# A change to a kernel

A Trainium2 kernel in Tile. Each change is traced through the code before it is run; then its result is given, and at the end why.

## The inputs

From the reference program:

~~~python
D_MODEL = 1024
BATCH = 1
SEQ = 256
DEPTH = 1
MEM_LEN = 256
HEAD_DIM = 64
LRU_WIDTH = D_MODEL // 2
LRU_BLOCKS = 8
LRU_BLOCK_W = LRU_WIDTH // LRU_BLOCKS
CONV_W = 4
LRU_C = 8.0
MOBA_HEADS = 4
MOBA_WIDTH = MOBA_HEADS * HEAD_DIM
MOBA_BLOCK = 256
MOBA_TOPK = 3
Q_CHUNK = 128
MEM_HEADS = 4
MEM_WIDTH = MEM_HEADS * HEAD_DIM
MIX_WIDTH = LRU_WIDTH + MOBA_WIDTH + MEM_WIDTH
IN_WIDTH = 2 * LRU_WIDTH + 3 * MOBA_WIDTH + MEM_WIDTH
D_FF = ((8 * D_MODEL // 3 + 127) // 128) * 128
NORM_EPS = 1e-6
DEPTH_2 = 2
CONV_DIM = 512
CONV_WIDTH = 3
NSA_HEADS = 8
NSA_GROUPS = 2
HEADS_PER_GROUP = NSA_HEADS // NSA_GROUPS
ROT_DIM = HEAD_DIM // 4
ROPE_THETA = 500000.0
CMP_BLOCK = 32
CMP_STRIDE = 16
CMP_HIDDEN = 256
SLC_BLOCK = 64
N_SELECT = 16
WINDOW = 512
MEM_HEAD_DIM = 128
D_FF_2 = 2816
Q_BLOCK = 128
EPS = 1e-6
NEG = -1e30
BIG = 1e30
MIX_IN = 3 * CONV_DIM + NSA_HEADS * HEAD_DIM + 6 * NSA_GROUPS * HEAD_DIM + 3 * NSA_HEADS + MEM_HEADS * MEM_HEAD_DIM + 3 * D_MODEL
def setup_inputs(seed=0):
    out = dict(first_inputs(seed))
    for name, value in second_inputs(seed + 1).items():
        if name != "x":
            out[name + "_2"] = value
    return out
def setup_inputs(seed=0):
    import zlib
    import numpy as np
    out = dict(_drawn_inputs(seed))
    spreads = {}
    factors = {'ffn1_norm': 3.093,
     'mix_norm': 3.153,
     'mem_norm': 8.0,
     'lru_a_b': 55.08,
     'lru_x_b': 46.236,
     'moba_q_norm': 8.0,
     'moba_k_norm': 8.0,
     'mem_q_norm': 8.0,
     'mem_k_norm': 8.0,
     'ffn2_norm': 10.843,
     'mem_norm_2': 39.869,
     'cmp_pos_k_2': 64.0,
     'cmp_k_b1_2': 200.0,
     'cmp_v_b1_2': 200.0,
     'lru_conv_b': 4.967,
     'ffn1_norm_pre_2': 38.467,
     'ffn1_norm_post_2': 55.275,
     'mix_norm_post_2': 30.786,
     'cmp_pos_v_2': 8.0,
     'cmp_k_w1_2': 8.0,
     'cmp_k_w2_2': 8.0,
     'cmp_v_w1_2': 8.0,
     'cmp_v_w2_2': 8.0,
     'w_branch_nsa_2': 6.361,
     'ffn2_norm_pre_2': 44.349,
     'ffn2_norm_post_2': 64.0,
     'conv_w_2': 4.635,
     'w_branch_conv_2': 4.719}
    for name, (base, spread) in spreads.items():
        noise = np.random.default_rng([zlib.crc32(name.encode()), seed]).standard_normal(out[name].shape)
        drawn = base * np.exp(spread * noise) if base else spread * noise
        out[name] = __import__('jax').numpy.asarray(drawn.astype(out[name].dtype))
    for name, factor in factors.items():
        out[name] = (out[name] * factor).astype(out[name].dtype)
    return out
~~~

## The kernel

This version passes the check below. Parts that the changes do not touch are left out, as marked.

~~~python
import math
from types import SimpleNamespace
from contextlib import ExitStack
import numpy as np
import concourse.bass as bass
import concourse.tile as tile
from concourse import mybir
from concourse._compat import with_exitstack
F32 = mybir.dt.float32
FR = mybir.dt.float32r
I32 = mybir.dt.int32
AF = mybir.ActivationFunctionType
ALU = mybir.AluOpType
AX = mybir.AxisListType.X
PS = bass.MemoryType.PSUM
MUL, ADD, SUB, MAX = ALU.mult, ALU.add, ALU.subtract, ALU.max
S, D, NG = 256, 1024, 11
EPS = 1e-6
GK = math.sqrt(2.0 / math.pi)
# ... lines 20 to 29 stand in the diff
        s.wp = e(tc.tile_pool(name="wp", bufs=8))
        s.wfp = e(tc.tile_pool(name="wfp", bufs=5))
        s.xp = e(tc.tile_pool(name="xp", bufs=2))
        s.tp = e(tc.tile_pool(name="tp", bufs=4))
        s.ps = e(tc.tile_pool(name="ps", bufs=2, space=PS))
    def small(s, name, n=1, bufs=None):
        return s.tp.tile([128, n], F32, name=name, bufs=bufs)
    def tr_bank(s):
        return s.ps.tile([128, 4, 128], F32, name="tr")
    def pin(s):
        return s.ps.tile([128, 512], F32, name="pin")
    def acc(s):
        return s.ps.tile([128, 512], F32, name="acc", bufs=4)
    def transposes(s, src, n):
        p, idn = s.tr_bank(), s.idn
        if src.dtype == FR:
            p, idn = p.bitcast(FR), s.idr
        for j in range(n):
            s.nc.tensor.transpose(p[:, j], src[:, j * 128:(j + 1) * 128], idn)
        return p
    def split(s, h, l, src):
        s.nc.scalar.activation(h, src, AF.Copy)
        s.nc.vector.tensor_tensor(l, src, h.bitcast(F32), op=SUB)
    def rsq(s, ss, n, w=1, scale=None):
        v = s.small(f"rv{w}", w)
# ... lines 55 to 57 left out
        return r
    def times(s, a, c, name):
        o = s.small(name)
        s.nc.vector.tensor_scalar(o, a, float(c), None, op0=MUL)
        return o
    def bcast_row(s, row):
        g = s.gp.tile([128, D], F32, name="G")
        s.nc.sync.dma_start(g, bass.AP(tensor=row.tensor, offset=row.offset, ap=[[0, 128], [1, D]]))
        return g
    def wload(s, src, n=1024):
        wf = s.wfp.tile([128, 1024], F32, name="wf")
        s.nc.sync.dma_start(wf[:, :n], src)
        return wf
    def halves(s, src, n=1024, pool=None):
        out = []
        pool = pool or s.wp
        for i in range(2):
            wf = s.wload(src[:, i * n:i * n + n], n)
            h = pool.tile([128, 1024], FR, name="wh")
            l = pool.tile([128, 1024], FR, name="wl")
            s.split(h[:, :n], l[:, :n], wf[:, :n])
            out.append((h, l))
        return out
    def mm3(s, p, ah, al, wh, wl, start, stop):
        mm = s.nc.tensor.matmul
# ... lines 83 to 88 stand in the diff
        s.idn = cp.tile([128, 128], F32, name="idn")
        with s.tc.tile_pool(name="jt", bufs=1) as jt:
            jp = jt.tile([128, 128], I32, name="jp")
            nc.gpsimd.iota(jp, pattern=[[1, 128]], base=0, channel_multiplier=-1)
            nc.vector.tensor_scalar(s.idn, jp, 0.0, None, op0=ALU.is_equal)
        s.mh = cp.tile([128, 16], F32, name="mh")
        nc.vector.memset(s.mh, -0.5)
        s.half = cp.tile([128, 1], F32, name="half")
        self = s
        def late():
            with s.tc.tile_pool(name="lt", bufs=1) as lp:
                consts(lp)
        def consts(lp):
            s.idr = cp.tile([128, 128], FR, name="idr")
            nc.scalar.activation(s.idr, s.idn, AF.Copy)
            jp = lp.tile([128, 256], I32, name="jp")
            nc.gpsimd.iota(jp, pattern=[[1, 256]], base=-128, channel_multiplier=-1)
            df = lp.tile([128, 256], F32, name="df")
            nc.vector.tensor_copy(df, jp)
            up = lp.tile([128, 256], F32, name="up")
            nc.vector.tensor_scalar(up, df, 0.0, -HUGE, op0=ALU.is_gt, op1=MUL)
            s.tri = cp.tile([128, 2, 128], FR, name="tri")
            for h in range(2):
                nc.scalar.activation(s.tri[:, h], up[:, 128:], AF.Copy)
            s.dist = cp.tile([128, 256], FR, name="dist")
# ... lines 114 to 162 left out
            s.gcol = cp.tile([128, 4], F32, name="gcol")
            nc.sync.dma_start(s.gcol, A["gcol"])
            s.gq8 = cp.tile([128, 2], F32, name="gq8")
            nc.vector.tensor_scalar(s.gq8, s.gcol[:, 0:4:2], 0.125, None, op0=MUL)
# ... lines 167 to 210 left out
    def prenorm(s, t, G, sp):
        nc = s.nc
        xh = s.xp.tile([128, 8, 128], FR, name="xh")
        xl = s.xp.tile([128, 8, 128], FR, name="xl")
        xg = sp.tile([128, D], F32, name="xg")
        for h in range(2):
            c = slice(h * 512, h * 512 + 512)
            nc.vector.tensor_tensor(xg[:, c], s.X[t][:, c], G[:, c], op=MUL)
            s.split(xh[:, h * 4:h * 4 + 4], xl[:, h * 4:h * 4 + 4], s.transposes(xg[:, c], 4))
# ... lines 220 to 222 left out
    def prenorm_first(s, g, w):
        nc = s.nc
        nc.scalar.activation(s.half, s.mh[:, :1], AF.Copy, scale=-1.0)
        gc = s.cp.tile([128, 8], F32, name="gc0")
        xh = [s.xp.tile([128, 4, 256], FR, name="xh") for _ in range(2)]
        xl = [s.xp.tile([128, 4, 256], FR, name="xl") for _ in range(2)]
        u = []
        for i in range(4):
            if i % 2 == 0:
                u += [(s.wp.tile([128, 1024], FR, name="wh"), s.wp.tile([128, 1024], FR, name="wl")) for _ in range(2)]
            xf = s.wload(s.A["xT"][:, i * 512:i * 512 + 512], 512)
# ... lines 234 to 237 left out
            for k in range(2):
                c = slice(k * 256, k * 256 + 256)
                j = i * 2 + k
                h, l = xh[j // 4][:, j % 4], xl[j // 4][:, j % 4]
                nc.scalar.activation(h, xf[:, c], AF.Copy, scale=gc[:, j:j + 1])
                nc.vector.scalar_tensor_tensor(l, xf[:, c], gc[:, j:j + 1], h.bitcast(F32), op0=MUL, op1=SUB)
            for k in range(2):
                c = slice(k * 512, k * 512 + 512)
                s.split(wh[:, c], wl[:, c], wf[:, c])
        xT = []
        for t in range(2):
# ... lines 249 to 252 left out
            xT.append((Turned(xh, t), Turned(xl, t), s.rsq(ss, D)))
        return xT, u
    def add_plain(s, t, acc, c):
        for n in range(2):
            d = slice(n * 512, n * 512 + 512)
            s.nc.vector.scalar_tensor_tensor(s.X[t][:, d], acc[n], c, s.X[t][:, d], op0=MUL, op1=ADD)
    def add_normed(s, t, acc, c, after, P, sp):
# ... lines 260 to 263 left out
        for n in range(2):
            d = slice(n * 512, n * 512 + 512)
            nc.scalar.activation(jk[:, d], acc[n], AF.Square, scale=c, accum_out=s2[:, n:n + 1])
# ... lines 267 to 271 left out
        nc.vector.tensor_scalar(f, r, c, float(after), op0=MUL, op1=MUL)
        for n in range(2):
            d = slice(n * 512, n * 512 + 512)
            nc.vector.scalar_tensor_tensor(s.X[t][:, d], y[:, d], f, s.X[t][:, d], op0=MUL, op1=ADD)
    def ffn(s, wi, wo, xT, post, sp, defer=3, hook=None, u0=None):
        nc = s.nc
        rh = Memo(lambda t: s.times(xT[t][2], 0.5, "rh"))
        acc, H, O, V = [None, None], {}, {}, {}
        def first(gs):
            us = [u0 if u0 and g == 0 else s.halves(wi[g, 0]) + s.halves(wi[g, 1]) for g in gs]
            todo = [(t, u, g) for u, g in zip(us, gs) for t in range(2)]
            for t, u, g in todo if u0 else sorted(todo, key=lambda a: a[0]):
                xh, xl, _ = xT[t]
                p = s.pin()
                for k in range(8):
                    wh, wl = u[k // 2]
                    c = slice((k % 2) * 512, (k % 2) * 512 + 512)
                    if g == 1 and k == 4:
                        xT[1]
                    s.mm3(p, xh[:, k], xl[:, k], wh[:, c], wl[:, c], k == 0, k == 7)
                th = sp.tile([128, 256], F32, name="th")
                nc.scalar.activation(th, p[:, :256], AF.Tanh, scale=rh[t])
                uu = sp.tile([128, 256], F32, name="uu")
                nc.vector.scalar_tensor_tensor(uu, th, 1.0, p[:, :256], op0=ADD, op1=MUL)
                vv = sp.tile([128, 256], F32, name="vv", bufs=4)
# ... lines 297 to 300 left out
        def turn(g):
            for t in range(2):
                q = s.transposes(V.pop((g, t)), 2)
                hh = sp.tile([128, 2, 128], FR, name=f"hh{t}", bufs=2 + t * defer)
                hl = sp.tile([128, 2, 128], FR, name=f"hl{t}", bufs=2 + t * defer)
                s.split(hh, hl, q[:, :2])
                H[g, t] = hh, hl
        def second(gs, t):
            if 0 in gs:
                acc[t] = [s.acc() for _ in range(2)]
            todo = [(g, j, n) for g in gs for j in range(2) for n in range(2)]
            for i, (g, j, n) in enumerate(todo if len(gs) == 1 else sorted(todo, key=lambda a: a[2])):
                if len(gs) > 1 and i == 9:
                    s.turn_next()
                hh, hl = H[g, t]
                wh, wl = O[g][j]
                c = slice(n * 512, n * 512 + 512)
                s.mm3(acc[t][n], hh[:, j], hl[:, j], wh[:, c], wl[:, c], g + j == 0, g == NG - 1 and j == 1)
# ... lines 319 to 331 left out
        for t in range(2):
            if t:
                second(range(NG - defer, NG), 1)
            c = s.small("c")
            nc.vector.tensor_tensor(c, rh[t], xT[t][2], op=MUL)
            post(t, acc[t], c)
    def mem_unit(s, src, g, tiles):
        nc = s.nc
        out = []
        for i in range(2):
            wf = s.wload(src[:, i * 1024:i * 1024 + 1024])
            h, l = tiles(i)
            for k in range(4):
                c = slice(k * 256, k * 256 + 256)
                j = i * 4 + k
                nc.scalar.activation(h[:, c], wf[:, c], AF.Copy, scale=g[:, j:j + 1])
                nc.vector.scalar_tensor_tensor(l[:, c], wf[:, c], g[:, j:j + 1], h[:, c].bitcast(F32), op0=MUL, op1=SUB)
            out.append((h, l))
        return out
    def mem_proj(s, mT, w):
        u = s.halves(w[0]) + s.halves(w[1])
        for t in range(2):
            p = s.pin()
            for k in range(8):
                wh, wl = u[k // 2]
                mh, ml = mT[k // 4]
# ... lines 358 to 363 stand in the diff
        for t in range(2):
            xh, xl, r = xT[t]
            for i, u in enumerate(us):
                p = s.pin()
                for k in range(8):
# ... lines 369 to 374 stand in the diff
        for t in range(2):
            xh, xl, r = xT[t]
            p = s.pin()
            for k in range(8):
# ... lines 379 to 384 stand in the diff
        for t in range(2):
            acc = [s.acc() for _ in range(2)]
            hh, hl = mT[t]
            for at, i in enumerate(order):
                for j in range(2):
                    if half and t == j == 0 and at in (1, 3):
                        half(at // 2)
                    if t and at * 2 + j == 5:
                        s.turn_next()
                    wh, wl = u[i][j]
                    k = 2 * i + j
                    for n in range(2):
                        c = slice(n * 512, n * 512 + 512)
                        s.mm3(acc[n], hh[:, k], hl[:, k], wh[:, c], wl[:, c],
                              i == order[0] and j == 0, i == order[-1] and j == 1)
            post(t, acc)
    def padded(s, mp, n, name):
        k = mp.tile([128, n, 2, 256], F32, name=name)
        s.nc.gpsimd.memset(k, 0.0)
        return k
    def pad_evac(s, k, t, src, scale=None):
        for h in range(2):
            o = slice(h * 64, h * 64 + 64)
            kw = {} if scale is None else dict(scale=scale[o])
# ... lines 409 to 414 stand in the diff
            nm = s.small("nm", 2)
            nc.vector.tensor_reduce(nm, sc, axis=AX, op=MAX, negate=True)
            P[i] = mp.tile([128, 2, W], F32, name="P", bufs=2)
            for h in range(2):
                nc.scalar.activation(P[i][:, h], sc[:, h], AF.Exp, bias=nm[:, h:h + 1], accum_out=sums[:, h:h + 1])
        def turn(i):
            n = items[i][0] // 64
            p = s.transposes(P.pop(i).rearrange("p h w -> p (h w)"), n)
            PT[i] = mp.tile([128, 4, 128], F32, name="PT", bufs=2)
            nc.vector.tensor_copy(PT[i][:, :n], p[:, :n])
        def product(i):
            items[i][3](PT.pop(i))
        for i in range(len(items) + lag[1]):
            for step, at in ((soft, i), (turn, i - lag[0]), (product, i - lag[1])):
                if 0 <= at < len(items):
                    step(at)
    def mix1(s, xT, mp):
        nc, A = s.nc, s.A
        gw = s.wload(A["gatew"]).rearrange("p (i c m) -> p i c m", i=2, c=4)
        tm = lambda: mp.tile([128, 512], F32, name="tm", bufs=4)
        kmT = s.padded(mp, 2, "kmT")
        vm = [mp.tile([128, 256], F32, name=f"vm{t}") for t in range(2)]
# ... lines 437 to 458 stand in the diff
                nc.scalar.activation(xb[:, c], LX[:, c, 1:257], AF.Identity, scale=w[:, 0:1], bias=w[:, 4:5])
                for j in range(1, 4):
                    nc.vector.scalar_tensor_tensor(xb[:, c], LX[:, c, 1 + j:257 + j], w[:, j:j + 1], xb[:, c],
                                                   op0=MUL, op1=ADD)
            tg = [mp.tile([128, 4, 256], F32, name=f"tg{i}") for i in range(2)]
            for i in range(2):
                for cc in range(2):
                    p = s.acc()
                    for c in range(2):
                        nc.tensor.matmul(p[:, c * 256:c * 256 + 256], gw[:, i, cc * 2 + c], xb[:, cc * 2 + c],
                                         start=True, stop=True)
                    for c in range(2):
                        nc.scalar.activation(tg[i][:, cc * 2 + c], p[:, c * 256:c * 256 + 256], AF.Tanh, scale=0.5,
                                             bias=s.hb[:, cc * 2 + c, i:i + 1])
            a = mp.tile([128, 4, 256], F32, name="LA")
            v = hs
            for c in range(4):
                nc.scalar.activation(a[:, c], tg[0][:, c], AF.Exp, scale=s.lc[:, c:c + 1], bias=s.lc[:, c:c + 1])
                nc.scalar.activation(v[:, c], tg[0][:, c], AF.Tanh, scale=s.lcn[:, c:c + 1], bias=s.lcn[:, c:c + 1])
            a2, sq = tg[0], LX[:, :, :256]
            nc.vector.tensor_tensor(a2, a, a, op=MUL)
            nc.vector.scalar_tensor_tensor(v, a2, 1.0, v, op0=ADD, op1=MUL)
            nc.vector.tensor_scalar(v, v, 1e-30, None, op0=MAX)
            nc.scalar.activation(a2, v, AF.Ln)
            nc.scalar.activation(a2, a2, AF.Exp, scale=-0.5)
            nc.vector.tensor_tensor(sq, v, a2, op=MUL)
            for c in (slice(0, 2), slice(2, 4)):
                e = mp.tile([128, 2, 256], F32, name="tm", bufs=4)
# ... lines 487 to 496 left out
        qT = mp.tile([128, 2, 256], F32, name="qT")
        kT = s.padded(mp, 2, "kT")
        cT = mp.tile([128, 2, 256], F32, name="cT")
        def heads():
            for t, p, r in s.proj(xT, A["w_in"][2]):
                Q3[t] = mp.tile([128, 768], F32, name="Q3", bufs=2)
                nc.scalar.activation(Q3[t][:, :512], p, AF.Copy, scale=r)
            for t, p, r in s.proj(xT, A["w_in"][3]):
                V[t] = mp.tile([128, 256], F32, name="V", bufs=2)
                nc.scalar.activation(V[t], p[:, :256], AF.Copy, scale=r)
                nc.scalar.activation(Q3[t][:, 512:], p[:, 256:], AF.Copy, scale=r)
                s.head_norm(Q3[t], 12, mp)
        def turned(t):
            d = slice(t * 128, t * 128 + 128)
            q = s.transposes(Q3[t][:, :512], 4)
            nc.scalar.activation(qT[:, :, d], q[:, :2], AF.Copy, scale=s.gq8[:, 0:1])
            s.pad_evac(kT, t, q[:, 2:], s.gcol[:, 1:2])
            q = s.transposes(Q3[t][:, 512:], 2)
            nc.scalar.activation(cT[:, :, d], q[:, :2], AF.Copy, scale=s.gq8[:, 1:2])
        sl = mp.tile([128, 4, 128], FR, name="sl")
        for h in range(4):
            nc.scalar.activation(sl[:, h], s.idn, AF.Copy, scale=float(2.0 ** (-2 * (h + 1))))
        yh = [s.xp.tile([128, 8, 128], FR, name="xh") for t in range(2)]
        yl = [s.xp.tile([128, 8, 128], FR, name="xl") for t in range(2)]
        def attend(t):
            W = 128 * (t + 1)
            d = slice(t * 128, t * 128 + 128)
            Y = s.acc()
            sm = s.small("sm8", 8)
            def near(hp):
                def scores():
                    sc = s.acc().rearrange("p (h w) -> p h w", h=2)[:, :, :W]
                    nc.tensor.matmul(sc, qT[:, hp, d], kT[:, hp, :, :W], start=True, stop=False)
# ... lines 530 to 537 left out
                                             V[k][:, hh * 64:hh * 64 + 64], start=k == 0, stop=k == t)
                return W, scores, sm[:, hp * 2:hp * 2 + 2], product
            def far(hp):
                def scores():
                    sc = s.acc().rearrange("p (h w) -> p h w", h=2)
                    nc.tensor.matmul(sc, cT[:, hp, d], kmT[:, hp], start=True, stop=True)
                    return sc
                def product(PT):
                    for h in range(2):
                        hh = hp * 2 + h
                        for k in range(2):
                            nc.tensor.matmul(Y[:, 256 + hh * 64:320 + hh * 64], PT[:, h * 2 + k],
                                             vm[k][:, hh * 64:hh * 64 + 64], start=k == 0, stop=k == 1)
                return 256, scores, sm[:, 4 + hp * 2:6 + hp * 2], product
            s.attention([near(0), near(1), far(0), far(1)], mp)
            rc = s.small("rc8", 8)
            nc.vector.reciprocal(rc, sm)
            y = mp.tile([128, 8, 64], F32, name="Q3", bufs=2)
            nc.vector.tensor_tensor(y, Y.rearrange("p (h w) -> p h w", h=8), rc[:, :, None].to_broadcast([128, 8, 64]), op=MUL)
            q = s.transposes(y.rearrange("p h w -> p (h w)"), 4)
            s.split(yh[t][:, 4:], yl[t][:, 4:], q)
        gT = []
        def gates():
            for t, p, r in s.proj(xT, A["w_in"][1]):
                g = tm()
# ... lines 563 to 569 stand in the diff
        heads()
        lru()
        turned(0)
        memory()
        turned(1)
        attend(0)
        gates()
        attend(1)
        kv2()
        for t in range(2):
            nc.vector.tensor_tensor(gT[t], gT[t], hs[:, :, t * 128:t * 128 + 128], op=MUL)
            s.split(yh[t][:, :4], yl[t][:, :4], gT[t])
        def post(t, acc):
            for n in range(2):
                d = slice(n * 512, n * 512 + 512)
                nc.vector.tensor_tensor(s.X[t][:, d], s.X[t][:, d], acc[n], op=ADD)
        return lambda: s.out_proj(list(zip(yh, yl)), A["w_out"], (2, 3, 0, 1),
                                  lambda t, acc: (post(t, acc), s.after(t)))
    def gelu2(s, x, w):
        nc = s.nc
        nc.scalar.activation(w, x, AF.Square)
        nc.vector.tensor_scalar(w, w, GC, 1.0, op0=MUL, op1=ADD)
        nc.vector.tensor_tensor(w, w, x, op=MUL)
        nc.scalar.activation(w, w, AF.Tanh, scale=GK)
        nc.vector.scalar_tensor_tensor(w, w, 1.0, x, op0=ADD, op1=MUL)
        return w
    def head_norm(s, q, n, mp):
        nc = s.nc
        j = s.sp.tile([128, D], F32, name="xg")
        nc.scalar.activation(j[:, :n * 64], q, AF.Square)
        ss = s.small(f"hs{n}", n, bufs=2)
        nc.vector.tensor_reduce(ss, j[:, :n * 64].rearrange("p (h w) -> p h w", w=64), axis=AX, op=ADD)
        r = s.rsq(ss, 64, n)
        q3 = q.rearrange("p (h w) -> p h w", w=64)
        nc.vector.tensor_tensor(q3, q3, r[:, :, None].to_broadcast([128, n, 64]), op=MUL)
    def mem_kv2(s, l, tm, tiles):
        nc, A = s.nc, s.A
        for part in range(2):
            if part == 0 or l:
                mT = s.mem_unit(A["memT2"], s.mg2[:, l], tiles)
            m = s.mk.tile([128, 2, 512] if part else [128, 4, 256], F32, name="vm2" if part else "km2")
            s.mkv[l, part] = m
            for t, p in s.mem_proj(mT, A["mem_w_kv2"][l, part]):
                if part:
                    nc.scalar.activation(m[:, t], p, AF.Copy, scale=s.rm["mem2", t])
# ... lines 615 to 622 stand in the diff
        A_ = mp.tile([128, 8, 16], F32, name="ra")[:, :m]
        B_ = mp.tile([128, 8, 16], F32, name="rb")[:, :m]
        bc = lambda a, n: a[:, None, :].to_broadcast([128, m, n])
        nc.vector.tensor_tensor(A_, src[:, :, :16], bc(s.cos2[:, t], 16), op=MUL)
        nc.vector.tensor_tensor(B_[:, :, :8], src[:, :, 8:16], bc(s.sin2[:, t, :8], 8), op=MUL)
        nc.vector.tensor_tensor(B_[:, :, 8:], src[:, :, :8], bc(s.sin2[:, t, 8:], 8), op=MUL)
        nc.vector.tensor_tensor(dst[:, :, :16], A_, B_, op=ADD)
    def mix2(s, l, xT, mp, P, sp):
        nc, A = s.nc, s.A
        big = lambda name, dt=F32: mp.tile([128, 4, 256], dt, name=name)
        tm = lambda: mp.tile([128, 512], F32, name="tm")
        r8 = Memo(lambda t: s.times(xT[t][2], 0.125, "r8"))
        rh = Memo(lambda t: s.times(xT[t][2], 0.5, "rh"))
        rq = Memo(lambda t: s.times(xT[t][2], 128 ** -0.5, "rq"))
        cv = mp.tile([128, 4, 3], F32, name="cv")
        nc.sync.dma_start(cv, A["conv_w"][l])
        w2 = mp.tile([128, 2, 2, 128], F32, name="w2")
        nc.sync.dma_start(w2, A["cmp_w2"][l])
        pos = mp.tile([128, 2, 16], F32, name="pos")
        nc.sync.dma_start(pos, A["cmp_pos"][l])
        kv, gate, cg, v = {}, {}, {}, SimpleNamespace(pc={})
        hg = mp.tile([128, 4, 30], F32, name="hg")
        kmT, vm = s.mkv[l, 0], s.mkv[l, 1]
        bh, bl, mh, ml = ([mp.tile([128, 4, 128], FR, name=f"{x}{t}") for t in range(2)] for x in ("bh", "bl", "mh", "ml"))
        def inputs():
            for i, t, p, r in s.proj_first(xT, (A["w_kv0"][l], A["w_cg"][l])):
                if i:
                    cg[t] = tm()
                else:
                    kv[t] = mp.tile([128, 512], F32, name="kv", bufs=2)
                nc.scalar.activation(cg[t] if i else kv[t], p, AF.Copy, scale=r)
        def blocks():
            Xe = mp.tile([128, 2, 16, 30], F32, name="b4b")
            pX = s.acc().rearrange("p (k g m) -> p k g m", k=2, g=2)
            for t in range(2):
                for par in range(2):
                    for k in range(2):
                        for g in range(2):
                            nc.tensor.matmul(pX[par * 64:par * 64 + 64, k, g, t * 64:t * 64 + 64],
                                             kv[t][:, k * 128 + g * 64:k * 128 + g * 64 + 64], s.sel[:, par], start=True, stop=True)
            for k in range(2):
                for g in range(2):
                    a = pX[:, k, g]
                    src = bass.AP(tensor=a.tensor, offset=a.offset, ap=[a.ap[0], [1, 16], [8, 15]])
                    nc.vector.tensor_tensor(Xe[:, k, :, g * 15:g * 15 + 15], src, pos[:, k, :, None].to_broadcast([128, 16, 15]), op=ADD)
            v.Xh = mp.tile([128, 2, 16, 30], FR, name="b4c")
            v.Xl = mp.tile([128, 2, 16, 30], FR, name="b4d")
            s.split(v.Xh, v.Xl, Xe)
        def conv_in():
            v.VT = VT = mp.tile([128, 4, 258], F32, name="b4a")
# ... lines 673 to 683 stand in the diff
                    x = v.VT[:, c, t * 128:t * 128 + 130]
                    nc.scalar.activation(y[:, c], x[:, :128], AF.Copy, scale=cv[:, c, 0:1])
                    for j in range(1, 3):
# ... lines 687 to 692 stand in the diff
            for i in range(16):
                wh, wl = w[i // 4]
                c = slice((i % 4) * 256, (i % 4) * 256 + 256)
                s.mm3(v.pc[k][:30, :256], v.Xh[:, k, i], v.Xl[:, k, i], wh[:, c], wl[:, c], i == 0, i == 15)
        def hidden_out(k):
            b1 = tm()[:30, :256]
            row = A["cmp_b1"][l, k * 256:k * 256 + 256]
            nc.sync.dma_start(b1, bass.AP(tensor=row.tensor, offset=row.offset, ap=[[0, 30], [1, 256]]))
            hx, hw = tm()[:30, :256], tm()[:30, :256]
            nc.vector.tensor_tensor(hx, v.pc[k][:30, :256], b1, op=ADD)
            s.gelu2(hx, hw)
            q = s.tr_bank()
            for j in range(2):
# ... lines 706 to 711 stand in the diff
                nc.scalar.activation(k, p[:, :256].rearrange("p (k w) -> p k w", w=64), AF.Copy, scale=r)
                g = s.small("g24", 24, bufs=2)
                nc.scalar.activation(g, p[:, 256:280], AF.Tanh, scale=rh[t])
                gate[t] = s.small("gate", 24, bufs=2)
                nc.vector.tensor_scalar(gate[t], g, 0.5, 0.5, op0=MUL, op1=ADD)
                s.rope(k, k, t, mp)
                k2 = k[:, :, None].to_broadcast([128, 4, 2, 64])
# ... lines 719 to 729 stand in the diff
                nc.scalar.activation(q, p.rearrange("p (h w) -> p h w", w=64), AF.Copy, scale=r8[t])
# ... lines 731 to 748 stand in the diff
            pk = s.acc()
            for h in range(2):
                nc.tensor.matmul(pk[:, :30], w2[:, 0, h], hg[:, h], start=h == 0, stop=h == 1)
            for h in range(2):
                o = slice(h * 64, h * 64 + 64)
                nc.scalar.activation(kc[o, :, h, :15], pk[o, :30].rearrange("p (g n) -> p g n", g=2), AF.Copy)
            gr = mp.tile([128, 2, 8, 16], F32, name="gr")
            nc.vector.memset(gr, 0.0)
            for h in range(2):
                for g in range(2):
                    nc.vector.tensor_copy(gr[:, h, g * 4:g * 4 + 4, :15],
                                          hg[:, 2 + h, g * 15:g * 15 + 15][:, None, :].to_broadcast([128, 4, 15]))
            pv = s.acc()
            for h in range(2):
                nc.tensor.matmul(pv[:, :64], gr[:, h].rearrange("p h n -> p (h n)"), w2[:, 1, h, :64], start=h == 0, stop=h == 1)
            v.VB = VB = mp.tile([128, 8, 64], F32, name="VB")
            nc.vector.tensor_tensor(VB, pv[:, None, :64].to_broadcast([128, 8, 64]), s.bm[:, :, None].to_broadcast([128, 8, 64]), op=MUL)
        ysum = [mp.tile([128, 8, 64], F32, name="ys", bufs=2) for _ in range(2)]
        def gated(sm, t, i, Y, first):
            ys = ysum[t]
            c = s.small("gc", 8)
            nc.vector.tensor_scalar(c, sm, 1e-30, None, op0=MAX)
            nc.vector.reciprocal(c, c)
            nc.vector.tensor_tensor(c, c, gate[t][:, i:24:3], op=MUL)
            cb = c[:, :, None].to_broadcast([128, 8, 64])
            Y3 = Y.rearrange("p (h w) -> p h w", w=64)
            if first:
                nc.vector.tensor_tensor(ys, Y3, cb, op=MUL)
            else:
                o = mp.tile([128, 8, 64], F32, name="tm")
# ... lines 779 to 784 stand in the diff
                nc.tensor.matmul(pc[:, j * 2:j * 2 + 2], v.qT[:, j, d], v.kc[:, j // 2], start=True, stop=True)
            e = mp.tile([128, 8, 16], F32, name="ce")
            cb = s.cb[:, t][:, None, :].to_broadcast([128, 8, 16])
            cm = s.cm[:, t][:, None, :].to_broadcast([128, 8, 16])
            nc.vector.tensor_tensor(e, pc, cb, op=ADD)
            mx = s.small("cx", 8)
            nc.vector.tensor_reduce(mx, e, axis=AX, op=MAX, negate=True)
            nc.vector.tensor_tensor(e, e, mx[:, :, None].to_broadcast([128, 8, 16]), op=ADD)
            nc.scalar.activation(e, e, AF.Exp)
            nc.vector.tensor_tensor(e, e, cm, op=MUL)
            sm = s.small("csm", 8)
            nc.vector.tensor_reduce(sm, e, axis=AX, op=ADD)
            q = s.transposes(e.rearrange("p h n -> p (h n)"), 1)
            eT = mp.tile([128, 128], F32, name="eT")
            nc.scalar.activation(eT, q[:, 0], AF.Copy)
            Y = s.acc()
            nc.tensor.matmul(Y, eT, v.VB.rearrange("p h w -> p (h w)"), start=True, stop=True)
            gated(sm, t, 0, Y, True)
        def nsa(t):
            d = slice(t * 128, t * 128 + 128)
            W = 128 * (t + 1)
            Y = [s.acc() for _ in range(2)]
            sm = s.small("ssm", 16)
            def head(h):
                def scores():
                    sc = s.acc().rearrange("p (k w) -> p k w", k=2)[:, :, :W]
                    for i in range(2):
                        nc.tensor.matmul(sc, v.qrT[h // 4][:, h % 4, d], v.KT[:, h // 4, i, :, :W], start=i == 0, stop=False)
# ... lines 813 to 824 left out
        def mem(t):
            d = slice(t * 128, t * 128 + 128)
            Y = s.acc()
            sm = s.small("msm", 4)
            def pair(hp):
                def scores():
                    sc = s.acc().rearrange("p (h w) -> p h w", h=2)
                    for h in range(2):
                        nc.tensor.matmul(sc[:, h], v.qmT[:, hp * 2 + h, d], kmT[:, hp * 2 + h], start=True, stop=True)
# ... lines 834 to 844 left out
            y = mp.tile([128, 4, 128], F32, name="tm")
            nc.vector.tensor_tensor(y, Y.rearrange("p (h w) -> p h w", h=4), rc[:, :, None].to_broadcast([128, 4, 128]), op=MUL)
            s.split(mh[t], ml[t], s.transposes(y.rearrange("p h w -> p (h w)"), 4))
        mts = []
        mg = [sp.tile([128, D], F32, name="xg") for _ in range(2)]
        def merged(t, h):
            k = slice(h * 4, h * 4 + 4)
            hh, hl = mts[t]
            s.split(hh[:, k], hl[:, k], s.transposes(mg[t][:, h * 512:h * 512 + 512], 4))
        def branch(at, n):
            br, yh, yl = ((0, bh, bl), (2, mh, ml), (1, bh, bl))[at]
            c = slice(n * 512, n * 512 + 512)
            ths = []
            for t, p, r in s.proj(xT, A["w_gate"][l, br, n]):
                th = mp.tile([128, 512], F32, name="th", bufs=3)
                nc.scalar.activation(th, p, AF.Tanh, scale=rh[t])
                ths.append(th)
            u = s.halves(A["w_br"][l, br, n])
            if at == 2 and n == 0:
                for t in range(2):
                    s.split(bh[t], bl[t], s.transposes(ysum[t].rearrange("p h w -> p (h w)"), 4))
            if at == 2 and n == 1:
                for t in range(2):
                    mts.append([s.xp.tile([128, 8, 128], FR, name=x) for x in ("xh", "xl")])
                for t in range(2):
                    merged(t, 0)
            for t in range(2):
                p = s.pin()
                for k in range(4):
                    wh, wl = u[k // 2]
                    d = slice((k % 2) * 512, (k % 2) * 512 + 512)
# ... lines 876 to 908 left out
    def run(s, stop=99):
        nc, A, tc = s.nc, s.A, s.tc
# ... lines 911 to 919 left out
        sp = s.sp = s.ctx2.enter_context(tc.tile_pool(name="sp", bufs=2))
        nxt, u0 = s.prenorm_first(stages[0][1], stages[0][2][0])
        s.mkv, s.fp = {}, None
        for i, st in enumerate(stages):
            xT, G = nxt, [None]
            nxt = Memo(lambda t, G=G: s.prenorm(t, G[0], sp))
            last = i + 1 == len(stages)
            def after(t):
                if last:
                    for d in (slice(0, 512), slice(512, D)):
# ... lines 930 to 937 left out
            if st[0] == "ffn":
                P = None if st[4] is None else s.bcast_row(st[4])
# ... lines 940 to 947 left out
                s.ffn(st[2], st[3], xT, post, s.fp, hook=None if i else s.late, u0=None if i else u0)
                continue
            s.close_ffn()
            if st[0] == "mix1":
                with tc.tile_pool(name="m0", bufs=1, reuse_waits="tile") as lt, \
                        tc.tile_pool(name="m1", bufs=1, reuse_waits="tile") as mp:
                    tail = s.mix1(xT, Parts(mp, {}, lt, ("mh0", "mh1", "ml0", "ml1")))
            else:
                l = st[2]
                P = s.bcast_row(st[3])
                with tc.tile_pool(name="m0", bufs=1, reuse_waits="tile") as lt, \
                        tc.tile_pool(name="m2", bufs=1, reuse_waits="tile") as mp:
                    mp2 = Parts(mp, {"P": 2, "PT": 2, "tm": 4}, lt,
                                ("bh0", "bh1", "bl0", "bl1", "mh0", "mh1", "ml0", "ml1", "th"))
                    if l:
                        s.mem_kv2(l, lambda: mp2.tile([128, 512], F32, name="tm"),
                                  lambda i: [s.wp.tile([128, 1024], FR, name=x) for x in ("wh", "wl")])
                    tail = s.mix2(l, xT, mp2, P, sp)
# ... lines 966 to 968 left out
    def open_ffn(s):
        s.fctx = ExitStack()
        s.fp = s.fctx.enter_context(s.tc.tile_pool(name="fp", bufs=2, reuse_waits="tile"))
        s.wq = s.fctx.enter_context(s.tc.tile_pool(name="wq", bufs=WQ, reuse_waits="tile"))
# ... lines 973 to 976 left out
class Turned:
    def __init__(s, parts, t):
        s.parts, s.c = parts, slice(t * 128, t * 128 + 128)
    def __getitem__(s, at):
        return s.parts[at[1] // 4][:, at[1] % 4, s.c]
# ... lines 982 to 988 left out
class Parts:
    def __init__(s, mp, bufs, last, names):
        s.mp, s.bufs, s.last, s.names = mp, bufs, last, names
    def tile(s, shape, dt, name, bufs=None):
        pool = s.last if name in s.names else s.mp
        return pool.tile(shape, dt, name=name, bufs=s.bufs.get(name, bufs))
@with_exitstack
def dense_hybrid(ctx, tc, A, out, stop=99):
# ... lines 997 to 1011 left out
def layout(i):
    i = {k: np.asarray(v) for k, v in i.items()}
    P = {}
    P["x"] = i["x"][0]
    P["xT"] = P["x"].T.reshape(8, 128, 256).transpose(1, 0, 2).reshape(128, 2048)
# ... lines 1017 to 1032 left out
    P["gcol"] = np.stack([np.tile(i[n][0], 2) for n in ("moba_q_norm", "moba_k_norm", "mem_q_norm", "mem_k_norm")], 1)
    gw = np.zeros((128, 2, 4, 128), np.float32)
    for a, n in enumerate(("lru_a_w", "lru_x_w")):
# ... lines 1036 to 1055 left out
    for n, o in (("w_u", 0), ("w_bg", 512), ("w_cg", 1024), ("w_q", 1536), ("w_qm", 2840)):
# ... lines 1057 to 1076 left out
    arrays, A = {}, {}
    for name, a in layout(inputs).items():
        arrays[f"in_{name}_dram"] = a
        A[name] = nc.dram_tensor(f"in_{name}_dram", a.shape, mybir.dt.from_np(a.dtype), kind="ExternalInput").ap()
# ... lines 1081 to 1085 left out
~~~

## The check

Each version is built for the chip and then run in the instruction-level simulator with its race detector on. The run must end, and the outputs must be finite and agree with the reference within bounds. A version can fail by a data race, a semaphore race, a deadlock, NaN or inf, wrong values, a read of memory that it has not written, or a refusal by the build. The simulator fills memory that was never written with NaN and refuses most reads of bytes that still belong to an earlier tile. Tile gives a tile its slot at its first write; tiles of one tag take their slots in the order in which the code first writes them, while other ready work may be reordered; a deadlock over slots is found when the kernel is built.

## Change 1, to the kernel above

~~~diff
--- before.py
+++ after.py
@@ -20,10 +20,12 @@
 GC = 0.044715
 HUGE = float(2.0 ** 100)
 WQ = 6
+KMB = 1
 class Dense:
     def __init__(s, ctx, tc, A, out):
         s.tc, s.nc, s.A, s.out = tc, tc.nc, A, out
         e = ctx.enter_context
+        s.pending = []
         s.mk = e(tc.tile_pool(name="mk", bufs=1))
         s.cp = e(tc.tile_pool(name="cp", bufs=1))
         s.gp = e(tc.tile_pool(name="gp", bufs=2))
@@ -83,6 +85,12 @@
         mm(p, ah, wh, start=start, stop=False)
         mm(p, ah, wl, start=False, stop=False)
         mm(p, al, wh, start=False, stop=stop)
+    def later(s, f):
+        s.pending.append(f)
+    def catch_up(s):
+        todo, s.pending = s.pending, []
+        for f in todo:
+            f()
     def setup(s):
         nc, A, cp = s.nc, s.A, s.cp
         s.X = [cp.tile([128, D], F32, name=f"x{t}") for t in range(2)]
@@ -358,6 +366,7 @@
                 c = slice((k % 2) * 512, (k % 2) * 512 + 512)
                 a = slice((k % 4) * 256 + t * 128, (k % 4) * 256 + t * 128 + 128)
                 s.mm3(p, mh[:, a], ml[:, a], wh[:, c], wl[:, c], k == 0, k == 7)
+            s.catch_up()
             yield t, p
     def proj_first(s, xT, ws):
         us = [s.halves(w[0]) + s.halves(w[1]) for w in ws]
@@ -369,6 +378,7 @@
                     wh, wl = u[k // 2]
                     c = slice((k % 2) * 512, (k % 2) * 512 + 512)
                     s.mm3(p, xh[:, k], xl[:, k], wh[:, c], wl[:, c], k == 0, k == 7)
+                s.catch_up()
                 yield i, t, p, r
     def proj(s, xT, w, n=512):
         u = s.halves(w[0], 2 * n) + s.halves(w[1], 2 * n)
@@ -379,6 +389,7 @@
                 wh, wl = u[k // 2]
                 c = slice((k % 2) * n, (k % 2) * n + n)
                 s.mm3(p[:, :n], xh[:, k], xl[:, k], wh[:, c], wl[:, c], k == 0, k == 7)
+            s.catch_up()
             yield t, p, r
     def out_proj(s, mT, w, order, post, half=None):
         u = {i: s.halves(w[i], pool=s.wp if i in order[:1] else s.wq) for i in order}
@@ -409,6 +420,7 @@
             s.nc.scalar.activation(k[o, :, h, t * 128:t * 128 + 128], src[o], AF.Copy, **kw)
     def attention(s, items, mp, lag=(1, 2)):
         nc, P, PT = s.nc, {}, {}
+        s.catch_up()
         def soft(i):
             W, scores, sums, _ = items[i]
             sc = scores()
@@ -437,22 +449,21 @@
         def memory():
             mT = s.mem_unit(A["memT1"], s.mg1, lambda i: [s.wp.tile([128, 1024], FR, name=x) for x in ("wh", "wl")])
             for t, p in s.mem_proj(mT, A["mem_w_kv"]):
-                km = mp.tile([128, 256], F32, name="km")
+                km = mp.tile([128, 256], F32, name="km", bufs=KMB)
                 nc.scalar.activation(km, p[:, :256], AF.Copy, scale=s.rm["mem1", t])
                 nc.scalar.activation(vm[t], p[:, 256:], AF.Copy, scale=s.rm["mem1", t])
                 s.head_norm(km, 4, mp)
-                q = s.transposes(km, 2)
-                s.pad_evac(kmT, t, q[:, :2], s.gcol[:, 3:4])
+                s.later(lambda t=t, km=km: s.pad_evac(kmT, t, s.transposes(km, 2)[:, :2], s.gcol[:, 3:4]))
         LX = mp.tile([128, 4, 260], F32, name="LX")
         def lru_in():
             nc.vector.memset(LX[:, :, :4], 0.0)
             for t, p, r in s.proj(xT, A["w_in"][0]):
                 e = tm()
                 nc.scalar.activation(e, p, AF.Copy, scale=r)
-                q = s.transposes(e, 4)
-                nc.scalar.activation(LX[:, :, 4 + t * 128:132 + t * 128], q, AF.Copy)
+                s.later(lambda t=t, e=e: nc.scalar.activation(LX[:, :, 4 + t * 128:132 + t * 128], s.transposes(e, 4), AF.Copy))
         hs = mp.tile([128, 4, 256], F32, name="LV")
         def lru():
+            s.catch_up()
             xb = mp.tile([128, 4, 256], F32, name="xb")
             for c in range(4):
                 w = s.col1[:, c]
@@ -563,7 +574,7 @@
                 nc.scalar.activation(g, p, AF.Copy, scale=r)
                 y = s.gelu2(g, tm())
                 gT.append(mp.tile([128, 4, 128], F32, name=f"tg{t}"))
-                nc.scalar.activation(gT[t], s.transposes(y, 4), AF.Copy, scale=0.5)
+                s.later(lambda t=t, y=y: nc.scalar.activation(gT[t], s.transposes(y, 4), AF.Copy, scale=0.5))
         def kv2():
             s.mem_kv2(0, tm, lambda i: [mp.tile([128, 1024], FR, name=f"m{x}{i}") for x in "hl"])
         lru_in()
@@ -615,8 +626,7 @@
                     continue
                 k = tm()
                 nc.scalar.activation(k, p, AF.Copy, scale=s.rm["mem2", t])
-                q = s.transposes(k, 4)
-                nc.scalar.activation(m[:, :, t * 128:t * 128 + 128], q, AF.Copy)
+                s.later(lambda t=t, k=k, m=m: nc.scalar.activation(m[:, :, t * 128:t * 128 + 128], s.transposes(k, 4), AF.Copy))
     def rope(s, dst, src, t, mp):
         nc = s.nc
         m = src.shape[1]
@@ -673,11 +683,9 @@
             nc.vector.memset(VT[:, :, :2], 0.0)
             for t, p, r in s.proj(xT, A["w_u"][l]):
                 nc.vector.scalar_tensor_tensor(cg[t], p, r, cg[t], op0=MUL, op1=MUL)
-                nc.scalar.activation(VT[:, :, 2 + t * 128:130 + t * 128], s.transposes(cg[t], 4), AF.Copy)
+                s.later(lambda t=t: nc.scalar.activation(VT[:, :, 2 + t * 128:130 + t * 128], s.transposes(cg[t], 4), AF.Copy))
         def conv():
-            for t, p, r in s.proj(xT, A["w_bg"][l]):
-                b = tm()
-                nc.scalar.activation(b, p, AF.Copy, scale=r)
+            def finish(t, b):
                 q = s.transposes(b, 4)
                 y = mp.tile([128, 4, 128], F32, name="tm")
                 for c in range(4):
@@ -687,6 +695,10 @@
                         nc.vector.scalar_tensor_tensor(y[:, c], x[:, j:j + 128], cv[:, c, j:j + 1], y[:, c], op0=MUL, op1=ADD)
                 nc.vector.tensor_tensor(y, y, q, op=MUL)
                 s.split(bh[t], bl[t], y)
+            for t, p, r in s.proj(xT, A["w_bg"][l]):
+                b = tm()
+                nc.scalar.activation(b, p, AF.Copy, scale=r)
+                s.later(lambda t=t, b=b: finish(t, b))
         def hidden(k):
             v.pc[k] = s.acc()
             w = s.halves(A["cmp_w1"][l, k, 0]) + s.halves(A["cmp_w1"][l, k, 1])
@@ -706,6 +718,11 @@
                 nc.tensor.transpose(q[:, j, :30], hw[:, j * 128:j * 128 + 128], s.idn[:30, :30])
             nc.scalar.activation(hg[:, k * 2:k * 2 + 2], q[:, :2, :30], AF.Copy, scale=0.5)
         def keys():
+            def turn_keys(t, parts):
+                for i, part in enumerate(parts):
+                    q = s.transposes(part.rearrange("p k d w -> p (k d w)"), 4)
+                    nc.scalar.activation(v.KT[:, :, i, :, t * 128:t * 128 + 128].rearrange("p g k n -> p k g n"),
+                                         q.rearrange("p (k g) n -> p k g n", k=2), AF.Copy)
             v.KT = mp.tile([128, 2, 2, 2, 256], FR, name="KT")
             for t, p, r in s.proj(xT, A["w_kv1"][l], 280):
                 k = mp.tile([128, 4, 64], F32, name="tm")
@@ -719,11 +736,15 @@
                 kh = mp.tile([128, 4, 2, 64], FR, name="tm")
                 kl = mp.tile([128, 4, 2, 64], FR, name="tm")
                 s.split(kh, kl, k2)
-                for i, part in enumerate((kh, kl)):
-                    q = s.transposes(part.rearrange("p k d w -> p (k d w)"), 4)
-                    nc.scalar.activation(v.KT[:, :, i, :, t * 128:t * 128 + 128].rearrange("p g k n -> p k g n"),
-                                         q.rearrange("p (k g) n -> p k g n", k=2), AF.Copy)
+                s.later(lambda t=t, parts=(kh, kl): turn_keys(t, parts))
         def queries():
+            def turn_queries(t, q, qr):
+                d = slice(t * 128, t * 128 + 128)
+                nc.scalar.activation(v.qT[:, :, d], s.transposes(q.rearrange("p h w -> p (h w)"), 4), AF.Copy)
+                for j in range(2):
+                    hl = mp.tile([128, 4, 2, 64], FR, name="tm")
+                    s.split(hl[:, :, 0], hl[:, :, 1], qr[:, j * 4:j * 4 + 4])
+                    nc.scalar.activation(v.qrT[j][:, :, d], s.transposes(hl.rearrange("p h k w -> p (h k w)"), 4), AF.Copy)
             v.qT, v.qrT = big("b4d"), [big("b4a", FR), big("b4c", FR)]
             for t, p, r in s.proj(xT, A["w_q"][l]):
                 q = mp.tile([128, 8, 64], F32, name="tm")
@@ -731,18 +752,13 @@
                 qr = mp.tile([128, 8, 64], F32, name="tm")
                 nc.vector.tensor_copy(qr, q)
                 s.rope(qr, q, t, mp)
-                d = slice(t * 128, t * 128 + 128)
-                nc.scalar.activation(v.qT[:, :, d], s.transposes(q.rearrange("p h w -> p (h w)"), 4), AF.Copy)
-                for j in range(2):
-                    hl = mp.tile([128, 4, 2, 64], FR, name="tm")
-                    s.split(hl[:, :, 0], hl[:, :, 1], qr[:, j * 4:j * 4 + 4])
-                    nc.scalar.activation(v.qrT[j][:, :, d], s.transposes(hl.rearrange("p h k w -> p (h k w)"), 4), AF.Copy)
+                s.later(lambda t=t, q=q, qr=qr: turn_queries(t, q, qr))
         def mem_queries():
             v.qmT = big("b4b")
             for t, p, r in s.proj(xT, A["w_qm"][l]):
                 q = tm()
                 nc.scalar.activation(q, p, AF.Copy, scale=rq[t])
-                nc.scalar.activation(v.qmT[:, :, t * 128:t * 128 + 128], s.transposes(q, 4), AF.Copy)
+                s.later(lambda t=t, q=q: nc.scalar.activation(v.qmT[:, :, t * 128:t * 128 + 128], s.transposes(q, 4), AF.Copy))
         def compressed_kv():
             v.kc = kc = mp.tile([128, 2, 2, 16], F32, name="kc")
             nc.vector.memset(kc, 0.0)
@@ -779,6 +795,7 @@
                 nc.vector.tensor_tensor(o, Y3, cb, op=MUL)
                 nc.vector.tensor_tensor(ys, ys, o, op=ADD)
         def compressed(t):
+            s.catch_up()
             d = slice(t * 128, t * 128 + 128)
             pc = s.acc()[:, :128].rearrange("p (h n) -> p h n", n=16)
             for j in range(4):
~~~

### Trace

1. The hunks in order.
- `KMB = 1` is a module constant, and `s.pending = []` is set before the pools open.
- `later` appends a closure. `catch_up` swaps the list out and runs it.
- `mem_proj`, `proj_first` and `proj` call `catch_up` after the `mm3` chain into tag `pin` and before the yield.
- `attention` calls it first.
- `memory` gives `km` `bufs=KMB` and defers transpose plus `pad_evac` (tags `tr`, `kmT`).
- `lru_in` defers e to `LX`; `lru` starts with `catch_up`.
- `gates` defers y to `gT[t]` (tags `tm`, `tg0`, `tg1`).
- `mem_kv2` defers k to `km2`.
- `conv_in` defers `cg[t]` to `VT` (tag `b4a`); `conv` defers all of `finish`.
- `keys` defers kh and kl to `KT`.
- `queries` defers qT, the two `hl` tiles and qrT; `mem_queries` defers q to qmT.
- `compressed` starts with `catch_up`.

2. Closure binding. A late-bound variable could name the wrong tile by the time the closure runs. `lambda t=t, km=km`, `t=t, e=e`, `t=t, y=y`, `t=t, k=k, m=m`, `t=t, b=b`, `parts=(kh, kl)` and `q=q, qr=qr` all bind at creation. `lambda t=t` in `conv_in` looks up `cg[t]` in a dict whose entries the printed lines do not reassign, and `VT` is a local set once. `gT[t]` is appended before its closure runs. No deferred function calls `catch_up`, so nothing re-enters, and the swap runs each closure once.

3. `km` with one buffer. Does km1 get its first write while km0 is still to be read? Trip t=0: km0 is written by ACT, `head_norm` scales it in place, and the closure is queued. The generator resumes for t=1: 8 `mm3` into `pin`, then `s.catch_up()` emits the transposes of km0 and `pad_evac(kmT, 0, ...)`. Only after the yield does `nc.scalar.activation(km, p[:, :256], ...)` write km1. The last read of km0 stands before that write in the code, and it waits on nothing made from km1. One slot suffices; the edge runs forward.

4. Second half of `kmT`. The closure for km1 is pending after `memory()`. Next come `turned(1)`, which reads Q3 and writes kT, and `attend(0)`, which takes `Y = s.acc()` and builds the items. `far(...)` only reads `kmT` inside `scores()`, called by `soft`, and `attention` runs `s.catch_up()` before it defines `soft`. The `kmT` columns 128 to 255 are written before that read.

5. `LX`. Closure e0 runs at t=1 of the same `proj`; e1 runs in the first trip of `heads()`. `lru()` comes after, and its own `catch_up` then finds an empty list. Columns 4..131 and 132..259 are both written, and the memset gives 0..3. `tm` holds at most e0 and e1 of four slots.

6. `gates`. Trip 0 takes g0 and w0; `gelu2` returns w, so y0 is w0. Trip 1 runs closure 0 first, then takes g1 and w1. `gT[0]` and `gT[1]` take tags `tg0` and `tg1`, last used by the `tg` pair in `lru`, whose reads stand earlier. Closure 1 runs at the head of `attention` in `attend(1)`. The later `tensor_tensor(gT[t], gT[t], hs...)` follows `kv2()`, so both are written. Only tag `tr` is added in PSUM there, beside Y in `acc`; the banks remain 2 + 2 + 4 = 8.

7. `mem_kv2`. Part 0 queues k0, which runs at t=1, and k1, which runs at t=0 of part 1's `mem_proj`. Could m be part 1's tile by then? `m=m` fixed it. Part 1 queues nothing, so nothing crosses from `mix1` into the following stage, nor from the l=1 call into the body of `mix2`. The `kmT = s.mkv[l, 0]` handle in `mix2` therefore names a tile already fully written.

8. `conv_in` then `conv`. VT's half 0 is written at `conv_in` t=1. Half 1 comes at the next catch-up, at the latest `conv` t=0 before its yield. `finish(0, b0)` runs at `conv` t=1 and reads `v.VT[:, c, 0:130]`; half 0 covered 2..129 and the memset 0..1. `finish(1, b1)` reads 128..257, all written. `v.VT` is not rebound by `queries`, which sets `qT` and `qrT`.

9. Tag `b4a` at one buffer. VT's last reader is now `finish(1)`, later than before. The next `b4a` first write is qrT[0] in `turn_queries(0)`, run at `queries` t=1. The t=0 catch-up of that same `proj` has already emptied any `finish(1)`. The release stays ahead of the demand. For `b4b`, `b4c` and `b4d` the new first writes only move later, while readers of Xh and Xl stay put.

10. `tm` in `mix2`, four slots. Could deferral exceed them? `turn_queries(0)` holds q0, qr0 and two `hl`: exactly four. q1 is written after, when q0 and qr0 have been read. `turn_queries(1)` again needs q1, qr1 and two more, before the next consumer takes one. `keys` leaves kh1 and kl1 pending; `conv` leaves b1, and `finish` adds y. The order of calls is in lines left out. If `hidden_out` falls under two pending tiles, b1 and hx fill the four; b1 is read by the add into hx before `gelu2` first writes hw, so slots taken from the free pool still suffice. No closed wait appears.

11. Readers without a proj in front. `compressed_kv` reads only `hg`, `w2` and `s.bm`. `compressed(t)` catches up before reading `v.qT`. `nsa` and `mem` read KT, qrT and qmT in scores under `attention`, which catches up first. `branch` reads bh and bl after its own `s.proj`, whose first trip empties the list.

12. Operands and ordering. The same instructions on the same engines are emitted; PE writes `tr`, and ACT and DVE evacuate it. ACT reads PSUM legally, and GpSimd gets nothing new. Each moved dependency is producer before consumer in the code, so the semaphores cover it.

13. Weighing. No fault was met. The riskiest new access is the one-slot `km` read after deferral, closed by `s.catch_up()` before `yield t, p` in `mem_proj`. Next is the four-slot `tm` under an unprinted call order. The forecast is that the version passes.

Verdict before the run: it passes the check (chance of passing: 88 in 100).

### Result

The version passed the check.

## Why change 1 passed

A near version read memory that it had not written, or went out of bounds:

~~~text
RuntimeError: Attempt to read data for sbuf tensor b4b_7142 (id: 1464) accessed memory that's potentially conflicting with
  - b4b_6513 (line 1008, id: 1351)
~~~

From that version to this one:

~~~diff
--- before.py
+++ after.py
@@ -421,4 +421,5 @@
     def attention(s, items, mp, lag=(1, 2)):
         nc, P, PT = s.nc, {}, {}
+        s.catch_up()
         def soft(i):
             W, scores, sums, _ = items[i]
@@ -463,4 +464,5 @@
         hs = mp.tile([128, 4, 256], F32, name="LV")
         def lru():
+            s.catch_up()
             xb = mp.tile([128, 4, 256], F32, name="xb")
             for c in range(4):
@@ -794,4 +796,5 @@
                 nc.vector.tensor_tensor(ys, ys, o, op=ADD)
         def compressed(t):
+            s.catch_up()
             d = slice(t * 128, t * 128 + 128)
             pc = s.acc()[:, :128].rearrange("p (h n) -> p h n", n=16)
~~~

Deferral is safe only if the list is emptied between the last closure queued and the first read of its target. The weak place is a closure left by t=1 of the last projection before the attention phases. In `mem_queries`, likely that last projection (the call order is in lines left out), the closure writes columns 128 to 255 of `v.qmT`, tag `b4b`. Draining inside `proj` cannot reach it until another projection runs. Here `s.catch_up()` at the head of `attention`, before any `soft`, emits it first.

The near version lacks this line. `b4b_7142` is likely `v.qmT` and `b4b_6513` likely `Xe`, the earlier `b4b` tile. The read, likely `v.qmT[:, hp * 2 + h, d]` at t=1, met bytes that still belonged to the earlier tile.

The rule, from the code and the message: dependencies follow the order in which the code emits instructions, so a read emitted before its write gets no wait for it. The near version has the same omission in `mix1`, since `attention` is shared: there `attend(0)` would read `kmT` columns 128 to 255 as the zeros of `padded`, finite and wrong. The message does not show this. The `catch_up` in `lru` is idle, since `heads()` drains the list after `lru_in()`.

On a chip. No chip run of this version is shown, and a pass in the simulator leaves that open.

The trace in hindsight. The forecast was right. Step 11 decided it, with step 4 for `kmT`: readers with no projection in front are covered by the calls in `compressed` and `attention`. Step 11 has one false claim: `compressed_kv` "reads only `hg`, `w2` and `s.bm`". It also reads `gr` and the banks `pk` and `pv`, all written inside it. Step 11 also rested on left-out lines for the `attention` calls in `nsa` and `mem`. Step 10 rested on an unprinted call order, and it did not count `cg[0]` and `cg[1]`, which also take `tm` slots in `mix2`; the pass settles that the build found no slot deadlock. Step 6 took the last reads of `tg0` and `tg1` partly from left-out lines.

To carry over. When work is queued and drained only by a later helper call, find for each queued write the first reader that has no such call in front of it, above all after the last loop trip, and check that a drain is emitted before that read.
